# A change to a kernel

A Trainium2 kernel in raw Bass. Each change is traced through the code before it is run; then its result is given, and at the end why.

## The inputs

From the reference program:

~~~python
D_MODEL = 1024
BATCH = 1
SEQ = 512
DEPTH = 1
MEM_LEN = 256
SSM_WIDTH = 512
SSM_GROUP = 16
SSM_GROUPS = SSM_WIDTH // SSM_GROUP
SSM_STATE = 64
SSM_DT_MIN = 1e-3
SSM_DT_MAX = 1e-1
SSM_EIG_CLIP = -1e-4
N_HEADS = 16
N_KV_HEADS = 4
HEAD_DIM = 64
GQA_GROUP = N_HEADS // N_KV_HEADS
CMP_BLOCK = 32
CMP_STRIDE = 16
CMP_HIDDEN = 256
SLC_BLOCK = 64
SLC_TOP_N = 8
WINDOW = 512
Q_BLOCK = 64
SEL_BIG = 1e9
X_HEADS = 4
X_HEAD_DIM = D_MODEL // X_HEADS
D_FF = 256 * ((8 * D_MODEL + 3 * 256 - 1) // (3 * 256))
DEEPNORM_ALPHA = (2.0 * DEPTH) ** 0.25
DEEPNORM_BETA = (8.0 * DEPTH) ** -0.25
LN_EPS = 1e-5
Q_WIDTH = N_HEADS * HEAD_DIM
KV_WIDTH = 2 * N_KV_HEADS * HEAD_DIM
IN_SPLITS = (SSM_WIDTH, Q_WIDTH, KV_WIDTH, KV_WIDTH, KV_WIDTH, 3 * N_HEADS, 2 * D_MODEL)
IN_WIDTH = sum(IN_SPLITS)
kernel_name = "hybrid_s5_nsa_deepnorm_layer"
~~~

The reference program's inputs, by name, type and shape:

~~~text
x: float32 [1, 512, 1024]
mem: float32 [1, 256, 1024]
ln_emb_g: float32 [1024]
ln_emb_b: float32 [1024]
w_in: float32 [1, 1024, 5168]
ssm_a_re: float32 [1, 32, 64]
ssm_a_im: float32 [1, 32, 64]
ssm_b_re: float32 [1, 32, 64, 16]
ssm_b_im: float32 [1, 32, 64, 16]
ssm_c_re: float32 [1, 32, 16, 64]
ssm_c_im: float32 [1, 32, 16, 64]
ssm_d: float32 [1, 512]
ssm_log_dt: float32 [1, 32]
ssm_w_glu: float32 [1, 512, 512]
ssm_b_glu: float32 [1, 512]
ssm_w_out: float32 [1, 512, 1024]
cmp_pos: float32 [1, 2, 32, 64]
cmp_w1: float32 [1, 2, 2048, 256]
cmp_b1: float32 [1, 2, 256]
cmp_w2: float32 [1, 2, 256, 64]
nsa_w_out: float32 [1, 1024, 1024]
w_out: float32 [1, 1024, 1024]
ln1_g: float32 [1, 1024]
ln1_b: float32 [1, 1024]
xattn_w_q: float32 [1, 1024, 1024]
xattn_w_kv: float32 [1, 1024, 2048]
xattn_w_o: float32 [1, 1024, 1024]
ln2_g: float32 [1, 1024]
ln2_b: float32 [1, 1024]
ffn_w_in: float32 [1, 1024, 5632]
ffn_w_out: float32 [1, 2816, 1024]
ln3_g: float32 [1, 1024]
ln3_b: float32 [1, 1024]
~~~

## The kernel

This version passes the check below. Parts that the changes do not touch are left out, as marked.

~~~python
import math
from contextlib import ExitStack
import concourse.bass as bass
from concourse import mybir
ALU = mybir.AluOpType
ACT = mybir.ActivationFunctionType
AX = mybir.AxisListType
F32 = mybir.dt.float32
F32R = mybir.dt.float32r
P = 128
D = 1024
T = 512
KT = D // P
MEM = 256
NG, GC, NS = 32, 16, 64
NGP = NG // 2
CH = 8
NCH = T // CH
NH, NKV, HD = 16, 4, 64
NCMP = 31
DFF = 2816
KF = DFF // P
XH = 4
ALPHA = 2.0 ** 0.25
EPS = 1e-5
MASKED = -1e30
MAX_FLOOR = -1e25
SLOPES = [2.0 ** (-8.0 * (h + 1) / NH) for h in range(NH)]
TWO_PI = 2 * math.pi
PI_A = 6.28125
PI_B = 0.0019340515136719
PI_C = TWO_PI - PI_A - PI_B
ROUND = 1.5 * 2.0 ** 23
C_U, C_Q, C_KVC, C_KVS, C_KVW, C_GN, C_GM = 0, 512, 1536, 2048, 2560, 3072, 3120
STAGES = [("u", 4), ("kvc", 4), ("q", 8), ("k", 4), ("gmixa", 4), ("glu", 2), ("gmixb", 4), ("sso", 4), ("v", 4),
          ("gmixc", 8), ("nsa", 8), ("wx", 16),
          ("xv", 8), ("xq", 8), ("xo", 8), ("fin", 2 * KF), ("fout", KF)]
BLOCKS = {}
UNITS = 4 * NH * 2
SCORE_BANKS = (0, 1, 6)
XSCORE_BANKS, XTURN = (2, 3, 0, 1), 3
DELTA_BANK = (0, 5)
TURN, PV = 8, 10
RING = 10
O_STEP = 11
CMP_SCORE, CMP_EXP, CMP_SUM, CMP_TURN, CMP_COPY = 16, 19, 21, 25, 26
def unit(u):
    return 4 * (u // 16 % 2) + u % 16 // 4, u // 2 % 2, u % 2, 3 - u // 32
_at = 0
for _n, _c in STAGES:
    BLOCKS[_n] = _at
    _at += _c
NBLOCKS = _at
def build(nc, I, out):
    KB = 1024
    BASE = 16512
    RG = 72 * KB
    RX = 104 * KB
    RC = 202 * KB
    def at(name, shape, off, dt=F32):
        return nc.alloc_sbuf_tensor_at(name, shape, dt, offset=BASE + int(off))
    wraw = [at(f"wraw{r}", [P, 1024], r * 4 * KB) for r in range(4)]
    wlo = [at(f"wlo{r}", [P, 1024], r * 4 * KB, F32R) for r in range(4)]
    whi = [at(f"whi{s}", [P, 1024], (16 + s * 4) * KB, F32R) for s in range(2)]
    whi_ffn = whi + [at(f"whi_ffn{s}", [P, 1024], RX + (82 + 4 * s) * KB, F32R) for s in range(2)]
    hF = at("hF", [P, KT, T], 24 * KB)
    hHi = at("hHi", [P, KT, T], 40 * KB, F32R)
    hLo = at("hLo", [P, KT, T], 56 * KB, F32R)
    G = at("G", [P, 2 * KT, T], RX)
    ident = at("ident", [P, P], RC)
    mean_w = at("mean_w", [P, P], RC + 512)
    alpha_w = at("alpha_w", [P, P], RC + 512)
    vecT = at("vecT", [P, 72], RC + 1024)
    ET = at("ET", [P, 2, 8, NGP], RC + 1536)
    gates = at("gates", [P, 4, 3 * NH], RC + 3072)
    cdist = at("cdist", [P, 4, 32], RC + 3840)
    c2 = RC + 4352
    slope_row = at("slope_row", [P, NH], c2)
    qscale = at("qscale", [P, 8], c2 + 1248)
    posT = at("posT", [P, 2, 16], c2 + 64)
    hidb = at("hidb", [P, 4], c2 + 192)
    Dcol = at("Dcol", [P, NG], c2 + 224)
    nmax = at("nmax", [P, 8], c2 + 352)
    sums = at("sums", [P, 2, 3, NH], c2 + 384)
    cmax = at("cmax", [P, NH], c2 + 768)
    wcmp = at("wcmp", [P, NH], c2 + 832)
# ... lines 87 to 100 left out
    LP = at("LP", [P, 2, 8, NGP], RG + 24 * KB)
    LD = at("LD", [P, 2, 8, NGP], RG + 25 * KB)
    FP = at("FP", [P, 2, 8, NGP], RG + 26 * KB)
# ... lines 104 to 113 left out
    H = at("H", [P, 2, NGP, NCH + 1], RX + 48 * KB)
    Ptmp = at("Ptmp", [P, NGP, CH, GC], RX + 48 * KB)
    UT = at("UT", [P, NG, NCH], RX + 57 * KB)
# ... lines 117 to 132 left out
    VA = at("VA", [P, 4, 512], RX + 32 * KB)
# ... lines 134 to 175 left out
    with ctx:
        def sem(name):
            return ctx.enter_context(nc.semaphore(name))
        bank = [ctx.enter_context(nc.psum_tensor(f"bank{i}", [P, 512], F32)) for i in range(8)]
        w_landed = [sem(f"w_landed{r}") for r in range(4)]
        w_hi_ready, w_lo_ready, w_used = sem("w_hi_ready"), sem("w_lo_ready"), sem("w_used")
        tile_act, tile_dve = sem("tile_act"), sem("tile_dve")
        hhi_ready, hlo_ready = sem("hhi_ready"), sem("hlo_ready")
# ... lines 184 to 230 left out
        ssum_ready = sem("ssum_ready")
        half_ready, shift_ready, delta_sum, delta_ready, dsq_ready, ctr_ready = (
            sem("half_ready"), sem("shift_ready"), sem("delta_sum"), sem("delta_ready"), sem("dsq_ready"),
            sem("ctr_ready"))
        sg_ready, sf_ready, shi_ready, slo_ready, fout_done = (
            sem("sg_ready"), sem("sf_ready"), sem("shi_ready"), sem("slo_ready"), sem("fout_done"))
        alpha_ready, row3_landed = sem("alpha_ready"), sem("row3_landed")
        var3_ready, sd3_ready, rstd3_ready, norm3_done = (
            sem("var3_ready"), sem("sd3_ready"), sem("rstd3_ready"), sem("norm3_done"))
        out_ready, out_stored = [sem("out_ready0"), sem("out_ready1")], sem("out_stored")
        block = ctx.enter_context(nc.Block())
        w_in, wX = I["w_in"][0], {k: I[k][0] for k in (
            "ssm_w_glu", "ssm_w_out", "nsa_w_out", "w_out", "xattn_w_q", "xattn_w_kv", "xattn_w_o",
            "ffn_w_in", "ffn_w_out")}
        def rows(w):
            return w.rearrange("(k p) n -> p k n", p=P)
        TA = {"kvc": 2, "q": 6, "k": 14, "gmixa": 18, "gmixb": 22, "gmixc": 26}
        TA_END = 34
        TD = {"sso": 2, "nsa": 10, "wx": 18, "xq": 34, "xo": 42, "fout": 50}
        GM = {"gmixa": 0, "gmixb": 4, "gmixc": 8}
        def hi_of(c):
            return whi_ffn[c % 4] if c >= BLOCKS["fin"] else whi[c % 2]
        def at_step(i, times, c):
            return c if i is None else i * times + c
        @block.sync
        def _(sp_):
            for a in range(4):
                sp_.dma_start(xtok[:, a, :], I["x"][0, a * P:(a + 1) * P, :]).then_inc(x_landed[a], 16)
            def load(c, i, dst, src):
                if i is not None or c >= 4:
                    sp_.wait_ge(w_used, at_step(i, 4, c - 3))
                for half in range(2):
                    sp_.dma_start(dst[half], src[half]).then_inc(w_landed[c % 4], 16)
            def by_k(c, src):
                nk = src.shape[1]
                dst = wraw[c % 4][:, :].rearrange("p (k n) -> p k n", k=nk)
                return [dst[:, 0:nk // 2], dst[:, nk // 2:nk]], [src[:, 0:nk // 2], src[:, nk // 2:nk]]
            def column_tile(c, i, w, c0):
                load(c, i, *by_k(c, rows(w)[:, :, bass.ds(c0, P)]))
            def row_tile(c, i, w, r0, c0):
                dst = [wraw[c % 4][:, 512 * e:512 * e + 512] for e in range(2)]
                load(c, i, dst, [w[bass.ds(r0, P), c0 + 512 * e:c0 + 512 * e + 512] for e in range(2)])
            def column_tiles(name, w, c0, tiles=None):
                b0 = BLOCKS[name]
                if tiles is None and dict(STAGES)[name] == 8:
                    with sp_.Fori(0, 2) as i:
                        for j in range(4):
                            column_tile(b0 + j, i, w, i * (4 * P) + (P * j + c0))
                else:
                    for t in tiles or range(dict(STAGES)[name]):
                        column_tile(b0 + t, None, w, P * t + c0)
            def row_tiles(name, w, c0):
                b0, count = BLOCKS[name], dict(STAGES)[name]
                with sp_.Fori(0, count // 4) as i:
                    for j in range(4):
                        row_tile(b0 + j, i, w, i * (4 * P) + P * j, c0)
                for t in range(count // 4 * 4, count):
                    row_tile(b0 + t, None, w, P * t, c0)
            def u_block(b):
                c = BLOCKS["u"] + b
                load(c, None, *by_k(c, rows(w_in)[:, 2 * b:2 * b + 2, C_U:C_U + 512]))
# ... lines 292 to 346 left out
            column_tiles("gmixc", w_in, C_GM + 8 * P, tiles=(2, 3, 4, 5, 6, 7))
            column_tiles("nsa", wX["nsa_w_out"], 0)
            for t in range(KT):
                column_tile(BLOCKS["wx"] + 2 * t, None, wX["w_out"], P * t)
                column_tile(BLOCKS["wx"] + 2 * t + 1, None, wX["xattn_w_kv"], P * t)
            row_tiles("xv", wX["xattn_w_kv"], D)
            column_tiles("xq", wX["xattn_w_q"], 0)
            column_tiles("xo", wX["xattn_w_o"], 0)
            with sp_.Fori(0, KF // 2) as i:
                for j in range(4):
                    column_tile(BLOCKS["fin"] + j, i, wX["ffn_w_in"], i * (2 * P) + (P * (j // 2) + DFF * (j % 2)))
            row_tiles("fout", wX["ffn_w_out"], 0)
            for a in range(4):
                for half in range(2):
                    sp_.wait_ge(out_ready[half], a + 1)
                    c = slice(512 * half, 512 * half + 512)
                    sp_.dma_start(out[0, a * P:(a + 1) * P, c], otok[a][:, c]).then_inc(out_stored, 16)
            sp_.wait_ge(out_stored, 8 * 16)
        @block.scalar
        def _(act):
            for r0, name in ((0, "ln_emb_g"), (8, "ln_emb_b"), (16, "ln1_g"), (24, "ln1_b"), (32, "ln2_g"),
                             (40, "ln2_b"), (48, "ln3_g"), (56, "ln3_b")):
                v = I[name] if name.startswith("ln_emb") else I[name][0]
                act.dma_start(vrows[r0:r0 + 8, :], v.rearrange("(k p) -> k p", p=P)).then_inc(vec_landed, 16)
            act.dma_start(vrows[64:68, :], I["ssm_b_glu"][0].rearrange("(k p) -> k p", p=P)).then_inc(vec_landed, 16)
            act.dma_start(vrows[68:72, :], I["cmp_b1"][0].rearrange("z (k p) -> (z k) p", p=P)).then_inc(vec_landed, 16)
            act.dma_start(dl[:, :], I["ssm_d"][0].rearrange("(g c) -> g c", c=GC)).then_inc(vec_landed, 16)
            act.dma_start(posl[:, :, :], I["cmp_pos"][0].rearrange("z (r q) d -> r z (q d)", q=2)).then_inc(
                vec_landed, 16)
            def split(c, i=None):
                act.wait_ge(w_landed[c % 4], at_step(i, 32, c // 4 * 32 + 32))
                if i is not None or c >= 2:
                    act.wait_ge(w_used, at_step(i, 4, c - 3 if c >= BLOCKS["fin"] else c - 1))
                act.activation(hi_of(c)[:, :], wraw[c % 4][:, :], ACT.Copy).then_inc(w_hi_ready, 1)
            def split_ahead(name):
                b0 = BLOCKS[name] + 1
                with act.Fori(0, dict(STAGES)[name] // 4) as i:
                    for j in range(4):
                        split(b0 + j, i)
            def square(n, m):
                act.wait_ge(xc_ready, KT * (n - 1) + m + 1)
                if m >= 4:
                    act.wait_ge(ssum_ready, 6 * (n - 1) + max(m - 4, 1))
                act.activation(sq[m % 4][:, :], xc[:, m, :], ACT.Square).then_inc(sq_ready, 1)
            def delta_square(n):
                act.wait_ge(delta_ready, n)
                act.activation(hsum[:, :], bank[DELTA_BANK[n - 1]][:, :], ACT.Square).then_inc(dsq_ready, 1)
            def deviation(n):
                act.wait_ge(var_ready, n)
                act.activation(rstd[:, :], rstd[:, :], ACT.Sqrt).then_inc(sd_ready, 1)
            def o_hi(a, g):
                a.wait_ge(pv_done, 16 * (g + 1))
                a.activation(hHi[:, 4 * (g % 2):4 * (g % 2) + 4, (3 - g // 2) * P:(4 - g // 2) * P],
                             bank[4 + g % 2][:, :].rearrange("p (k n) -> p k n", k=4), ACT.Copy).then_inc(ohi_ready, 1)
            def xo_hi(a, h):
                for dt in range(2):
                    a.wait_ge(xo_done, 2 * h + dt + 1)
                    a.activation(xoHi[:, 2 * h + dt, :], bank[6 + dt][:, :], ACT.Copy).then_inc(xohi_ready, 1)
            def h_hi(a, n, m, col):
                a.wait_ge(nrm_ready, KT * (n - 1) + m + 1)
                a.activation(hHi[:, m, :], xc[:, m, :], ACT.Identity, scale=vecT[:, col + m:col + m + 1],
                             bias=vecT[:, col + 8 + m:col + 9 + m]).then_inc(hhi_ready, 1)
                a.activation(hF[:, m, :], xc[:, m, :], ACT.Identity, scale=vecT[:, col + m:col + m + 1],
                             bias=vecT[:, col + 8 + m:col + 9 + m]).then_inc(hf_ready, 1)
            act.wait_ge(var0_ready, 1)
            act.activation(rinv[:, :], rinv[:, :], ACT.Sqrt).then_inc(sd0_ready, 1)
            split(0)
            act.wait_ge(par_landed, 48)
            act.activation(araw[2][:, :, :], ldt[:, :, None].to_broadcast([NGP, 2, NS]), ACT.Exp).then_inc(dt_ready, 1)
            for k in range(KT):
                act.wait_ge(hf0_ready, k + 1)
                act.activation(hHi[:, k, :], hF[:, k, :], ACT.Copy).then_inc(hhi_ready, 1)
                if k == 3:
                    split(1)
            for ri in range(2):
                act.wait_ge(ct_turned, ri + 1)
# ... lines 423 to 427 left out
            act.activation(sp["er"][:, :], sp["er"][:, :], ACT.Exp).then_inc(mag_ready, 1)
            split(2)
            act.wait_ge(angle_ready, 1)
            act.activation(sp["s"][:, :], sp["th"][:, :], ACT.Sin).then_inc(sin_ready, 1)
            act.activation(sp["s2"][:, :], sp["th"][:, :], ACT.Sin, scale=0.5).then_inc(sin_ready, 1)
            for c in range(3, 6):
                split(c)
            act.wait_ge(w_used, BLOCKS["u"] + 4)
            for r in range(4):
                act.activation(U1[:, :, r, :], bank[2 + r][:, :].rearrange("p (g c) -> p g c", g=NG), ACT.Copy).then_inc(
                    u1_ready, 1)
            def key_tile(name, t, row, scale=None):
                c = BLOCKS[name] + t
                split(c + 2)
                act.wait_ge(w_used, c + 1)
                if scale is None:
                    act.activation(kqT[:, row + t, :], bank[t % 2][:, :], ACT.Copy).then_inc(tile_act, 1)
                else:
                    act.activation(kqT[:, row + t, :], bank[t % 2][:, :], ACT.Identity, scale=scale).then_inc(tile_act, 1)
            def gate_tile(name, t):
                c = BLOCKS[name] + t
                split(c + 2)
                act.wait_ge(w_used, c + 1)
                act.activation(G[:, GM[name] + t, :], bank[t % 2][:, :], ACT.Sigmoid).then_inc(tile_act, 1)
            for t in range(4):
# ... lines 453 to 480 left out
            for t in range(1, 4):
                gate_tile("gmixa", t)
            split(BLOCKS["glu"] + 2)
            split(BLOCKS["glu"] + 3)
            act.wait_ge(vec_ready, 1)
            act.wait_ge(w_used, BLOCKS["glu"] + 2)
            for m in range(4):
                act.activation(yF[:, m, :], bank[2 + m][:, :], ACT.Sigmoid, bias=vecT[:, 64 + m:65 + m]).then_inc(glu_sig, 1)
# ... lines 489 to 494 left out
            for b in range(4):
                split(BLOCKS["sso"] + b + 2)
            for b in range(4):
                split(BLOCKS["v"] + b + 2)
            act.wait_ge(gate_done, 1)
            act.activation(gateT, bank[6][0:3 * NH, :], ACT.Sigmoid).then_inc(gate_sig, 1)
            for j in range(4):
                act.wait_ge(hidb_ready, j + 1)
                src = bank[2 + j][:, 0:NKV * NCMP].rearrange("p (h n) -> p h n", h=NKV)
                if j < 2:
                    dst = hidK[:, j, :, 0:NCMP]
                else:
                    dst, src = hidV[:, j - 2, :, :, 0:NCMP], src[:, :, None, :].to_broadcast([P, NKV, 4, NCMP])
                act.activation(dst, src, ACT.Gelu_apprx_tanh, bias=hidb[:, j:j + 1]).then_inc(hid_ready, 1)
            gate_tile("gmixc", 0)
            gate_tile("gmixc", 1)
            def compressed_exp(qi):
                act.wait_ge(tc_ready, qi + 1)
                act.activation(Tc[:, :, :], Tc[:, :, :], ACT.Exp).then_inc(pc_ready, 1)
            compressed_exp(0)
            for t in range(2, 8):
                c = BLOCKS["gmixc"] + t
                if t < 7:
                    split(c + 2)
                act.wait_ge(w_used, c + 1)
                act.activation(G[:, GM["gmixc"] + t, :], bank[t % 2][:, :], ACT.Sigmoid).then_inc(tile_act, 1)
            for u in range(UNITS + PV):
# ... lines 522 to 525 left out
                    act.activation(Sr[u % RING][:, 0:n], Sr[u % RING][:, 0:n], ACT.Exp, bias=nmax[:, u % 8:u % 8 + 1],
                                   scale=-1.0, accum_out=sums[:, qi % 2, 1 + br, h:h + 1]).then_inc(exp_done, 1)
                if u % 32 == CMP_EXP and u // 32 < 3:
                    compressed_exp(u // 32 + 1)
                v = u - TURN
                if 0 <= v < UNITS and v % 2 == 1:
                    n = P * (unit(v)[3] + 1)
                    act.wait_ge(turned, v + 1)
                    if v >= 4:
                        act.wait_ge(pv_done, v - 3)
                    act.activation(PTr[v % 4][:, 0:n], bank[3][:, 0:n], ACT.Copy).then_inc(turned_act, 1)
                if u % 16 == O_STEP and u > 16:
                    o_hi(act, (u // 16) - 1)
            o_hi(act, 7)
            act.dma_start(memF[:, :, :], I["mem"][0].rearrange("(a p) n -> p a n", p=P)).then_inc(mem_landed, 16)
            for stage in ("nsa", "wx"):
                if stage == "wx":
                    for j in range(4):
                        act.wait_ge(mem_turned, j + 1)
                        act.activation(memHi[:, 2 * j:2 * j + 2, :], bank[2 + j][:, :].rearrange(
                            "p (k n) -> p k n", k=2), ACT.Copy).then_inc(memhi_ready, 1)
                    for j in range(16):
                        split(BLOCKS["wx"] + 1 + j)
                        for m in {10: (0, 1, 2, 3), 12: (4, 5), 14: (6,), 15: (7,)}.get(j, ()):
                            square(1, m)
                else:
                    for t in range(KT + 1):
                        if t < KT:
                            split(BLOCKS["nsa"] + t + 1)
                        if t >= 1:
                            act.wait_ge(mf_ready, t)
                            act.activation(mHi[:, t - 1, :], mF[(t - 1) % 2][:, :], ACT.Copy).then_inc(mhi_ready, 1)
            delta_square(1)
            deviation(1)
            for b in range(8):
                split(BLOCKS["xv"] + b + 1)
                if b < 4:
                    h_hi(act, 1, 2 * b, 16)
                    h_hi(act, 1, 2 * b + 1, 16)
            split_ahead("xq")
            for n in range(4 * XH):
                h, qi = n // 4, n % 4
                act.wait_ge(xmax_ready, n + 1)
                if n >= 4:
                    act.wait_ge(xt_done, n - 3)
                act.activation(xP[n % 4][:, :], bank[XSCORE_BANKS[n % 4]][:, 0:MEM], ACT.Exp, bias=xmax[:, n % 4:n % 4 + 1],
                               accum_out=xsum[:, n % 4:n % 4 + 1]).then_inc(xexp_done, 1)
                if qi == 3 and h >= 1:
                    xo_hi(act, h - 1)
            xo_hi(act, XH - 1)
            for t in range(8):
                split(BLOCKS["xo"] + t + 1)
                if t == 7:
                    split(BLOCKS["fin"] + 1)
                for m in {5: (0, 1, 2, 3), 6: (4, 5), 7: (6, 7)}.get(t, ()):
                    square(2, m)
            delta_square(2)
            deviation(2)
            split(BLOCKS["fin"] + 2)
            for m in range(KT):
                h_hi(act, 2, m, 32)
            for i, name in enumerate(("ln3_g", "ln3_b")):
                act.dma_start(row3[i][:, :], I[name][0:1, :].to_broadcast([P, D])).then_inc(row3_landed, 16)
            b0 = BLOCKS["fin"]
            def gate_split(i, t):
                split(b0 + 2 * t + 3, i)
            def hidden_hi(i, t, which):
                act.wait_ge(sf_ready, i * 2 + (t + 3))
                act.activation(sHi[:, i * 2 + t, :], sF[which][:, :], ACT.Copy).then_inc(shi_ready, 1)
            def silu(i, t):
                split(b0 + 2 * t + 4, i)
                act.wait_ge(w_used, at_step(i, 4, b0 + 2 * t + 1))
                act.wait_ge(sf_ready, at_step(i, 2, t + 1))
                act.activation(sg[t][:, :], bank[2 * t][:, :], ACT.Silu).then_inc(sg_ready, 1)
            gate_split(None, 0)
            silu(None, 0)
            gate_split(None, 1)
            hidden_hi(0, 0, 0)
            silu(None, 1)
            with act.Fori(1, KF // 2) as i:
# ... lines 606 to 610 left out
            for c in range(BLOCKS["fout"] + 3, NBLOCKS):
                split(c)
            def scale_row(a):
                act.wait_ge(rstd3_ready, a + 1)
                act.activation(otok[a][:, 0:512], otok[a][:, 0:512], ACT.Identity, scale=sd3[:, a:a + 1]).then_inc(
                    norm3_done, 1)
# ... lines 617 to 623 left out
        def _(pool):
            steps = [0]
            def link(ins):
                steps[0] += 1
                ins.then_inc(pool_step, 1)
                pool.wait_ge(pool_step, steps[0])
# ... lines 630 to 635 left out
            link(pool.affine_select(out=cdist[:, :, :], in_=cdist[:, :, :], compare_op=ALU.is_ge, fill=MASKED, base=-31,
                                    pattern=[[P, 4], [-16, 32]], channel_multiplier=1))
            def lo(c, i=None):
                pool.wait_ge(w_hi_ready, at_step(i, 4, c + 1))
                pool.tensor_tensor(wlo[c % 4][:, :], wraw[c % 4][:, :], hi_of(c)[:, :].bitcast(F32),
                                   ALU.subtract).then_inc(w_lo_ready, 1)
            def lo_range(first, end):
                with pool.Fori(0, (end - first) // 4) as i:
                    for j in range(4):
                        lo(first + j, i)
                for c in range(end - (end - first) % 4, end):
                    lo(c)
            def h_lo(m, count):
                pool.wait_ge(hhi_ready, count + m + 1)
                if count:
                    pool.wait_ge(hf_ready, count - KT + m + 1)
                pool.tensor_tensor(hLo[:, m, :], hF[:, m, :], hHi[:, m, :].bitcast(F32), ALU.subtract).then_inc(
                    hlo_ready, 1)
            lo(0)
            h_lo(0, 0)
            h_lo(1, 0)
            for b in range(1, 4):
                h_lo(2 * b, 0)
                h_lo(2 * b + 1, 0)
                lo(b)
            pool.wait_ge(h0_turned, KT)
            pool.memset(Mst[:, 0:CH - 1, :, :], 0.0).then_inc(m_zero, 1)
            lo_range(4, BLOCKS["gmixc"] + 2)
            pool.wait_ge(hid_done, 4)
            link(pool.iota(dist[:, :], [[1, T]], base=P - T, channel_multiplier=-1, allow_small_or_imprecise_dtypes=True))
            pool.affine_select(out=dist[:, :], in_=dist[:, :], compare_op=ALU.is_ge, fill=MASKED, base=T - P,
                               pattern=[[-1, T]], channel_multiplier=1).then_inc(dist_ready, 1)
            lo_range(BLOCKS["gmixc"] + 2, BLOCKS["nsa"] + 1)
            for u in range(UNITS):
                m, br, e, qi = unit(u)
                h, n = 2 * m + e, P * (qi + 1)
                pool.wait_ge(winv_ready, u // 2 + 1)
                pool.tensor_scalar(Sr[u % RING][:, 0:n], Sr[u % RING][:, 0:n], winv[:, u // 2 % 4, e:e + 1],
                                   gates[:, qi, 3 * h + 1 + br:3 * h + 2 + br], ALU.mult, ALU.mult).then_inc(scaled, 1)
            lo(BLOCKS["nsa"] + 1)
            lo_range(BLOCKS["nsa"] + 2, BLOCKS["fin"])
            lo(BLOCKS["fin"])
            lo(BLOCKS["fin"] + 1)
            lo(BLOCKS["fin"] + 2)
            for m in range(KT):
                h_lo(m, 16)
            lo(BLOCKS["fin"] + 3)
            lo_range(BLOCKS["fin"] + 4, NBLOCKS)
            for a in range(4):
                pool.wait_ge(norm3_done, a + 1)
                pool.tensor_tensor(otok[a][:, 0:512], otok[a][:, 0:512], row3[1][:, 0:512], ALU.add).then_inc(
                    out_ready[0], 1)
        @block.vector
        def _(dve):
            steps = [0]
            def link(ins):
                steps[0] += 1
                ins.then_inc(dve_step, 1)
                dve.wait_ge(dve_step, steps[0])
            def tt(o, a, b, op):
                return dve.tensor_tensor(o, a, b, op)
            dve.memset(nmax[:, :], 0.0).then_inc(tile_act, 2)
            dve.memset(cmax[:, :], 0.0).then_inc(tile_dve, 2)
# ... lines 699 to 760 left out
            def cmul(dst, d0, n, a, a0, y):
                x = [a[:, ri, a0:a0 + n, :] for ri in range(2)]
                y = [part[:, None, :].to_broadcast([P, n, NGP]) for part in y]
                tt(cm[0][:, 0:n, :], x[0], y[0], ALU.mult)
                tt(cm[1][:, 0:n, :], x[1], y[1], ALU.mult)
                tt(cm[2][:, 0:n, :], x[0], y[1], ALU.mult)
                link(tt(cm[3][:, 0:n, :], x[1], y[0], ALU.mult))
                tt(dst[:, 0, d0:d0 + n, :], cm[0][:, 0:n, :], cm[1][:, 0:n, :], ALU.subtract)
                link(tt(dst[:, 1, d0:d0 + n, :], cm[2][:, 0:n, :], cm[3][:, 0:n, :], ALU.add))
            def power(t, i):
                return t[:, 0, i, :], t[:, 1, i, :]
# ... lines 772 to 822 left out
            def advance(c1, c0, n, e):
                def col(c):
                    return H[:, :, :, c:c + 8 * (n - 1) + 1:8]
                cur, prev = col(c1), col(c0)
                er = ET[:, 0, e, :][:, None, :, None].to_broadcast([P, 2, NGP, n])
                ei = ET[:, 1, e, :][:, :, None].to_broadcast([P, NGP, n])
                tt(st1[:, :, :, 0:n], prev, er, ALU.mult)
                tt(st2[:, 0, :, 0:n], prev[:, 1], ei, ALU.mult)
                link(tt(st2[:, 1, :, 0:n], prev[:, 0], ei, ALU.mult))
                link(tt(cur, cur, st1[:, :, :, 0:n], ALU.add))
                tt(cur[:, 0], cur[:, 0], st2[:, 0, :, 0:n], ALU.subtract)
                link(tt(cur[:, 1], cur[:, 1], st2[:, 1, :, 0:n], ALU.add))
# ... lines 835 to 868 left out
            for t in range(KT):
                if t % 2:
                    dve.wait_ge(w_used, BLOCKS["sso"] + t // 2 + 1)
                else:
                    dve.wait_ge(sso_tile, t // 2 + 1)
# ... lines 874 to 879 left out
            dve.tensor_copy(Xc[:, :, NKV, 0:32:2], posT[:, :, :]).then_inc(pos_ready, 1)
            dve.wait_ge(w_used, BLOCKS["v"] + 4)
            for a in range(4):
                dve.tensor_copy(VA[:, a, :], bank[2 + a][:, :]).then_inc(v_ready, 1)
# ... lines 884 to 905 left out
            def o_lo(g):
                dve.wait_ge(ohi_ready, g + 1)
                dst = slice(4 * (g % 2), 4 * (g % 2) + 4), slice((3 - g // 2) * P, (4 - g // 2) * P)
                tt(hLo[:, dst[0], dst[1]], bank[4 + g % 2][:, :].rearrange("p (k n) -> p k n", k=4),
                   hHi[:, dst[0], dst[1]].bitcast(F32), ALU.subtract).then_inc(olo_ready, 1)
            def compressed_scores(qi):
                dve.wait_ge(cscore_done, qi + 1)
                if qi >= 1:
                    dve.wait_ge(cturned, qi)
                link(tt(Tc[:, :, :], bank[7][:, :].rearrange("p (h n) -> p h n", h=NH),
                        cdist[:, 3 - qi, None, :].to_broadcast([P, NH, 32]), ALU.add))
                link(dve.tensor_reduce(cmax[:, :], Tc[:, :, :], AX.X, ALU.max))
                link(dve.tensor_scalar(cmax[:, :], cmax[:, :], MAX_FLOOR, None, ALU.max))
                link(tt(Tc[:, :, :], Tc[:, :, :], cmax[:, :, None].to_broadcast([P, NH, 32]), ALU.subtract))
                tt(Tc[:, :, :], Tc[:, :, :], slope_row[:, :, None].to_broadcast([P, NH, 32]), ALU.mult).then_inc(
                    tc_ready, 1)
            def compressed_sums(qi):
                dve.wait_ge(pc_ready, qi + 1)
                link(dve.tensor_reduce(wcmp[:, :], Tc[:, :, :], AX.X, ALU.add))
                link(dve.tensor_scalar(wcmp[:, :], wcmp[:, :], 1e-30, None, ALU.max))
                link(dve.reciprocal(wcmp[:, :], wcmp[:, :]))
                if qi == 0:
                    dve.wait_ge(gate_ready, 1)
                link(tt(wcmp[:, :], wcmp[:, :], gates[:, 3 - qi, 0:3 * NH:3], ALU.mult))
                tt(Tc[:, :, :], Tc[:, :, :], wcmp[:, :, None].to_broadcast([P, NH, 32]), ALU.mult).then_inc(csum_ready, 1)
            def compressed_copy(qi):
                dve.wait_ge(cturned, qi + 1)
                if qi >= 2:
                    dve.wait_ge(pv_done, 32 * (qi - 1))
                dve.tensor_copy(PTc[qi % 2][:, :, :], bank[7][:, :].rearrange("p (h n) -> p h n", h=NKV)).then_inc(ptc_ready, 1)
# ... lines 936 to 974 left out
            with dve.Fori(0, 4) as i:
                for s in range(2):
                    dve.wait_ge(w_used, i * 2 + (b0 + s + 1))
                    tt(mF[s][:, :], bank[s][:, :], G[:, i * 2 + (s + KT), :], ALU.mult).then_inc(tile_dve, 1)
                    dve.wait_ge(tile_dve, i * 2 + (TD["nsa"] + s + 1))
                    tt(mF[s][:, :], mF[s][:, :], G[:, i * 2 + s, :], ALU.add).then_inc(mf_ready, 1)
                    dve.wait_ge(mhi_ready, i * 2 + (s + 1))
# ... lines 982 to 987 left out
            def residual(n, t, c, after):
                dve.wait_ge(w_used, c + 1)
                dve.scalar_tensor_tensor(out=hF[:, t, :], in0=hF[:, t, :], scalar=ALPHA, in1=bank[t % 2][:, :],
                                         op0=ALU.mult, op1=ALU.add).then_inc(tile_dve, 1)
                three, six = 3 * (n - 1), 6 * (n - 1)
                if t in (1, 2, 3):
                    dve.wait_ge(tile_dve, after)
                    if t >= 2:
                        dve.wait_ge(half_ready, three + t - 1)
                    tt(hsum[:, :], hsum[:, :] if t >= 2 else hF[:, 0, :], hF[:, t, :], ALU.add).then_inc(half_ready, 1)
                if t == 4:
                    dve.wait_ge(shift_ready, n)
# ... lines 1000 to 1004 left out
                if t >= 5:
                    dve.wait_ge(xc_ready, KT * (n - 1) + t + 1)
                    if t >= 6:
                        dve.wait_ge(delta_sum, three + t - 5)
                    tt(hsum[:, :], hsum[:, :] if t >= 6 else xc[:, 4, :], xc[:, t, :], ALU.add).then_inc(delta_sum, 1)
                for m in {5: (1, 2, 3), 6: (4, 5, 6)}.get(t, ()):
                    dve.wait_ge(sq_ready, KT * (n - 1) + m + 1)
                    if m >= 2:
                        dve.wait_ge(ssum_ready, six + m - 1)
                    tt(ssum[:, :], ssum[:, :] if m >= 2 else sq[0][:, :], sq[m % 4][:, :], ALU.add).then_inc(ssum_ready, 1)
            def shifted(m):
                dve.scalar_tensor_tensor(out=xc[:, m, :], in0=bank[6][:, :], scalar=-2.0, in1=hF[:, m, :],
                                         op0=ALU.mult, op1=ALU.add).then_inc(xc_ready, 1)
            def normalize(n, between):
                def recentre(m):
                    tt(xc[:, m, :], xc[:, m, :], bank[DELTA_BANK[n - 1]][:, :], ALU.subtract).then_inc(ctr_ready, 1)
# ... lines 1021 to 1034 left out
            def stream_lo(m):
                dve.wait_ge(hf_ready, m + 1)
                dve.wait_ge(hhi_ready, KT + m + 1)
                tt(hLo[:, m, :], hF[:, m, :], hHi[:, m, :].bitcast(F32), ALU.subtract).then_inc(hlo_ready, 1)
            b0 = BLOCKS["wx"]
            for t in range(KT):
                residual(1, t, b0 + 2 * t, TD["wx"] + 2 * t + 1)
                dve.wait_ge(w_used, b0 + 2 * t + 2)
                dve.tensor_copy(kxT[:, t, :], bank[2 + t % 2][:, 0:MEM]).then_inc(tile_dve, 1)
            normalize(1, lambda m: stream_lo(m - 2) if m >= 2 else None)
            for m in (6, 7):
                stream_lo(m)
            dve.wait_ge(w_used, BLOCKS["xv"] + 8)
            for a in range(2):
                for half in range(2):
# ... lines 1050 to 1052 left out
            with dve.Fori(0, 4) as i:
                for s in range(2):
                    dve.wait_ge(w_used, i * 2 + (b0 + s + 1))
                    dve.tensor_scalar(qx[:, i * 2 + s, :], bank[s][:, :], (D // XH) ** -0.5, None, ALU.mult).then_inc(
                        tile_dve, 1)
            def xo_lo(h):
                for dt in range(2):
                    dve.wait_ge(xohi_ready, 2 * h + dt + 1)
                    tt(xoLo[:, 2 * h + dt, :], bank[6 + dt][:, :], xoHi[:, 2 * h + dt, :].bitcast(F32),
                       ALU.subtract).then_inc(xolo_ready, 1)
            NX = 4 * XH
            for n in range(NX + XTURN + 1):
# ... lines 1065 to 1082 left out
                if n % 4 == 3 and n >= 7:
                    xo_lo(n // 4 - 1)
            b0 = BLOCKS["xo"]
            for t in range(KT):
                residual(2, t, b0 + t, TD["xo"] + t + 1)
            normalize(2, lambda m: None)
            dve.tensor_scalar(alpha_w[:, :], ident[:, :], ALPHA, None, ALU.mult).then_inc(alpha_ready, 1)
            b0 = BLOCKS["fin"]
            with dve.Fori(0, KF // 2) as i:
                for t in range(2):
                    dve.wait_ge(w_used, i * 4 + (b0 + 2 * t + 2))
                    dve.wait_ge(sg_ready, i * 2 + (t + 1))
                    tt(sF[t][:, :], sg[t][:, :], bank[2 * t + 1][:, :], ALU.mult).then_inc(sf_ready, 1)
# ... lines 1096 to 1110 left out
                link(last)
                dve.wait_ge(sd3_ready, a + 1)
                dve.reciprocal(sd3[:, a:a + 1], sd3[:, a:a + 1]).then_inc(rstd3_ready, 1)
                dve.wait_ge(rstd3_ready, a + 1)
                second = otok[a][:, 512:1024]
                dve.scalar_tensor_tensor(out=second, in0=second, scalar=sd3[:, a:a + 1], in1=row3[1][:, 512:1024],
                                         op0=ALU.mult, op1=ALU.add).then_inc(out_ready[1], 1)
        @block.tensor
        def _(pe):
            def mm(o, w, a, start, stop):
                return pe.matmul(o, w, a, start=start, stop=stop)
            def mm3(o, w_hi, w_lo, a_hi, a_lo, start, stop):
                mm(o, w_hi, a_hi, start, False)
                mm(o, w_hi, a_lo, False, False)
                return mm(o, w_lo, a_hi, False, stop)
            def dense_tile(c, bk, a_hi, a_lo, i=None, n=T, made=None):
                pe.wait_ge(w_lo_ready, at_step(i, 4, c + 1))
                for k in range(KT):
                    if made:
                        pe.wait_ge(*made(k))
                    w = slice(P * k, P * k + P)
                    last = mm3(bank[bk][:, 0:n], whi[c % 2][:, w], wlo[c % 4][:, w], a_hi[:, k, :], a_lo[:, k, :],
                               k == 0, k == KT - 1)
                last.then_inc(w_used, 1)
            def tile_stage(name, a_hi, a_lo, freed, base, n=T, made=None, after={}):
                b0, count = BLOCKS[name], dict(STAGES)[name]
                def tile(i, t):
                    pe.wait_ge(freed, at_step(i, 4, base + t - 1))
                    dense_tile(b0 + t, t % 2, a_hi, a_lo, i, n, made if t == 0 else None)
                if after:
                    for t in range(count):
                        tile(None, t)
                        if t in after:
                            after[t]()
                else:
                    with pe.Fori(0, count // 4) as i:
                        for t in range(4):
                            tile(i, t)
            def front_tile(name, t):
                pe.wait_ge(tile_act, TA[name] + t - 1)
                dense_tile(BLOCKS[name] + t, t % 2, hHi, hLo)
            pe.wait_ge(ident_ready, 1)
            pe.wait_ge(vec_landed, 16 * 12)
# ... lines 1154 to 1181 left out
            for b in range(4):
                hi, lo = whi[(BLOCKS["u"] + b) % 2], wlo[(BLOCKS["u"] + b) % 4]
                pe.wait_ge(w_lo_ready, BLOCKS["u"] + b + 1)
                for kk in range(2):
# ... lines 1186 to 1188 left out
                    for r in range(4):
                        a_hi, a_lo = hHi[:, k, r:T:4], hLo[:, k, r:T:4]
                        last = mm3(bank[2 + r][:, :], a_hi, a_lo, hi[:, w], lo[:, w], k == 0, k == KT - 1)
                last.then_inc(w_used, 1)
            pe.wait_ge(ct_ready, 2)
            for t in range(4):
# ... lines 1195 to 1236 left out
                def y_out(gp, e):
                    return bank[2 + 2 * (q % 2) + e][64 * e:64 * e + 64, P * (gp % 4):P * (gp % 4) + P]
# ... lines 1239 to 1258 left out
            for b in range(2):
                hi, lo = whi[(BLOCKS["glu"] + b) % 2], wlo[(BLOCKS["glu"] + b) % 4]
                pe.wait_ge(w_lo_ready, BLOCKS["glu"] + b + 1)
                for kk in range(2):
                    for m in range(4):
                        w = slice(512 * kk + P * m, 512 * kk + P * m + P)
                        k = 2 * b + kk
                        last = mm3(bank[2 + m][:, :], hi[:, w], lo[:, w], gHi[:, k, :], gLo[:, k, :],
                                   k == 0, k == 3)
                last.then_inc(w_used, 1)
            for t in range(4):
                front_tile("gmixb", t)
            pe.wait_ge(ylo_ready, 4)
            pe.wait_ge(tile_act, TA["gmixb"] + 4)
            for t in range(KT):
# ... lines 1274 to 1278 left out
                for k in range(4):
                    w = slice(256 * k + P * (t % 2), 256 * k + P * (t % 2) + P)
                    last = mm3(bank[t % 2][:, :], hi[:, w], lo[:, w], yHi[:, k, :], yLo[:, k, :], k == 0, k == 3)
                last.then_inc(w_used if t % 2 else sso_tile, 1)
            for b in range(4):
                hi, lo = whi[(BLOCKS["v"] + b) % 2], wlo[(BLOCKS["v"] + b) % 4]
                pe.wait_ge(w_lo_ready, BLOCKS["v"] + b + 1)
                for kk in range(2):
                    k = 2 * b + kk
                    w = slice(512 * kk, 512 * kk + 512)
                    for a in range(4):
                        tok = slice(P * a, P * a + P)
                        last = mm3(bank[2 + a][:, :], hHi[:, k, tok], hLo[:, k, tok], hi[:, w], lo[:, w],
                                   k == 0, k == KT - 1)
                last.then_inc(w_used, 1)
            pe.wait_ge(wg_landed, 16)
            for k in range(KT):
# ... lines 1296 to 1326 left out
            def compressed_scores(qi):
                if qi >= 1:
                    pe.wait_ge(ptc_ready, qi)
                for m in range(8):
                    last = mm(bank[7][:, 64 * m:64 * m + 64], qT[:, m, P * (3 - qi):P * (3 - qi) + P], kcT[:, m // 2, :, :], True, True)
                last.then_inc(cscore_done, 1)
            def compressed_turn(qi):
                pe.wait_ge(csum_ready, qi + 1)
                for kv in range(NKV):
                    last = pe.transpose(bank[7][:, P * kv:P * kv + P], Tc[:, 4 * kv:4 * kv + 4, :].rearrange(
                        "p h n -> p (h n)"), ident[:, :])
                last.then_inc(cturned, 1)
# ... lines 1339 to 1348 left out
            for u in range(UNITS + PV):
# ... lines 1350 to 1363 left out
                if 0 <= v < UNITS:
                    qi = unit(v)[3]
                    pe.wait_ge(scaled, v + 1)
                    if v >= 2:
                        pe.wait_ge(turned_act if v % 2 else turned_dve, v // 2)
                    for kt in range(qi + 1):
                        last = pe.transpose(bank[2 + v % 2][:, P * kt:P * kt + P], Sr[v % RING][:, P * kt:P * kt + P],
# ... lines 1371 to 1373 left out
                if 0 <= w < UNITS and w % 2 == 1:
# ... lines 1375 to 1390 left out
                    last.then_inc(pv_done, 2)
            tile_stage("nsa", hHi, hLo, tile_dve, TD["nsa"], made=lambda k: (olo_ready, 7 + k // 4))
            pe.wait_ge(mem_landed, 16)
            for j in range(4):
# ... lines 1395 to 1400 left out
            def shift(n):
                pe.wait_ge(pool_const, 1)
                pe.wait_ge(half_ready, 3 * n)
                mm(bank[6][:, :], mean_w[:, :], hsum[:, :], True, True).then_inc(shift_ready, 1)
            def variance(n):
                pe.wait_ge(ssum_ready, 6 * n)
                mm(bank[7][:, :], mean_w[:, :], ssum[:, :], True, False)
                pe.wait_ge(delta_sum, 3 * n)
                mm(bank[DELTA_BANK[n - 1]][:, :], mean_w[:, :], hsum[:, :], True, True).then_inc(delta_ready, 1)
                pe.wait_ge(sq_ready, KT * n)
                mm(bank[7][:, :], mean_w[:, :], sq[3][:, :], False, True).then_inc(var_done, 1)
            b0 = BLOCKS["wx"]
            for t in range(KT):
                pe.wait_ge(tile_dve, TD["wx"] + (2 * t - 3 if t >= 2 else t - 1))
                dense_tile(b0 + 2 * t, t % 2, mHi, mLo, made=(lambda k: (mlo_ready, k + 1)) if t == 0 else None)
                if t == 4:
                    shift(1)
                if t >= 2:
                    pe.wait_ge(tile_dve, TD["wx"] + 2 * t - 2)
                else:
                    pe.wait_ge(memlo_ready, 4)
                dense_tile(b0 + 2 * t + 1, 2 + t % 2, memHi, memLo, n=MEM)
            variance(1)
            pe.wait_ge(tile_dve, TD["xq"])
            for k in range(KT):
                hi, lo = whi[(BLOCKS["xv"] + k) % 2], wlo[(BLOCKS["xv"] + k) % 4]
                pe.wait_ge(w_lo_ready, BLOCKS["xv"] + k + 1)
                for a in range(2):
                    tok = slice(P * a, P * a + P)
                    for half in range(2):
                        w = slice(512 * half, 512 * half + 512)
                        last = mm3(bank[2 + 2 * a + half][:, :], memHi[:, k, tok], memLo[:, k, tok], hi[:, w],
                                   lo[:, w], k == 0, k == KT - 1)
                last.then_inc(w_used, 1)
            pe.wait_ge(ctr_ready, KT)
            tile_stage("xq", hHi, hLo, tile_dve, TD["xq"], made=lambda k: (hlo_ready, KT + k + 1))
            pe.wait_ge(xv_ready, 1)
            pe.wait_ge(tile_dve, TD["xo"])
            NX = 4 * XH
            for n in range(NX + XTURN + 1):
                if n < NX:
                    h, qi = n // 4, n % 4
                    if n >= 4:
                        pe.wait_ge(xexp_done, n - 3)
                    for kk in range(2):
                        last = mm(bank[XSCORE_BANKS[n % 4]][:, 0:MEM], qx[:, 2 * h + kk, P * qi:P * qi + P], kxT[:, 2 * h + kk, :],
                                  kk == 0, kk == 1)
# ... lines 1448 to 1457 left out
                if n % 4 == 3 and n >= 7:
# ... lines 1459 to 1463 left out
                    for dt in range(2):
# ... lines 1465 to 1467 left out
                        last.then_inc(xo_done, 1)
            tile_stage("xo", xoHi, xoLo, tile_dve, TD["xo"], made=lambda k: (xolo_ready, k + 1),
                       after={4: lambda: shift(2)})
            variance(2)
            b0 = BLOCKS["fin"]
            def gate_up(i, t):
                pe.wait_ge(sf_ready, i * 2 + (t + 1))
                for s in range(2):
                    c = b0 + 2 * t + s
                    pe.wait_ge(w_lo_ready, i * 4 + (c + 1))
                    for k in range(KT):
                        w = slice(P * k, P * k + P)
                        last = mm3(bank[2 * t + s][:, :], hi_of(c)[:, w], wlo[c % 4][:, w], hHi[:, k, :], hLo[:, k, :],
                                   k == 0, k == KT - 1)
                    last.then_inc(w_used, 1)
            for k in range(KT):
                w = slice(P * k, P * k + P)
                pe.wait_ge(hhi_ready, 2 * KT + k + 1)
                for s in range(2):
                    pe.wait_ge(w_lo_ready, b0 + s + 1)
                    mm(bank[s][:, :], hi_of(b0 + s)[:, w], hHi[:, k, :], k == 0, False)
                    mm(bank[s][:, :], wlo[(b0 + s) % 4][:, w], hHi[:, k, :], False, False)
            for s in range(2):
                for k in range(KT):
                    pe.wait_ge(hlo_ready, 2 * KT + k + 1)
                    last = mm(bank[s][:, :], hi_of(b0 + s)[:, P * k:P * k + P], hLo[:, k, :], False, k == KT - 1)
                last.then_inc(w_used, 1)
            gate_up(0, 1)
            with pe.Fori(1, KF // 2) as i:
# ... lines 1497 to 1509 left out
            def down(k, a, half, stop=False):
                c = b0 + k
                tok, w = slice(P * a, P * a + P), slice(512 * half, 512 * half + 512)
                return mm3(bank[2 * a + half][:, :], sHi[:, k, tok], sLo[:, k, tok], hi_of(c)[:, w], wlo[c % 4][:, w],
                           False, stop)
            for k in range(KF - 2):
                pe.wait_ge(w_lo_ready, b0 + k + 1)
                for a in range(4):
                    for half in range(2):
                        last = down(k, a, half)
                last.then_inc(w_used, 1)
            pe.wait_ge(w_lo_ready, NBLOCKS)
            for a in range(4):
# ... lines 1523 to 1525 left out
_INS = ['x', 'mem', 'ln_emb_g', 'ln_emb_b', 'w_in', 'ssm_a_re', 'ssm_a_im', 'ssm_b_re', 'ssm_b_im', 'ssm_c_re',
# ... lines 1527 to 1529 left out
def kernel(**inputs):
# ... lines 1531 to 1535 left out
    for name in _INS:
        a = np.ascontiguousarray(inputs[name])
        arrays[f"in_{name}"] = a
        tensors[name] = nc.dram_tensor(f"in_{name}", a.shape, mybir.dt.from_np(a.dtype), kind="ExternalInput").ap()
    out = nc.dram_tensor("out_0", (1, T, D), F32, kind="ExternalOutput").ap()
# ... lines 1541 to 1544 left out
~~~

## The check

Each version is built for the chip and then run in the instruction-level simulator with its race detector on. The run must end, and the outputs must be finite and agree with the reference within bounds. A version can fail by a data race, a semaphore race, a deadlock, NaN or inf, wrong values, a read of memory that it has not written, or a refusal by the build. The simulator fills memory that was never written with NaN and refuses most reads of bytes that still belong to an earlier tile.

## Change 1, to the kernel above

~~~diff
--- before.py
+++ after.py
@@ -51,6 +51,7 @@
     BLOCKS[_n] = _at
     _at += _c
 NBLOCKS = _at
+FOUR_FROM = BLOCKS["wx"] + 2
 def build(nc, I, out):
     KB = 1024
     BASE = 16512
@@ -62,7 +63,7 @@
     wraw = [at(f"wraw{r}", [P, 1024], r * 4 * KB) for r in range(4)]
     wlo = [at(f"wlo{r}", [P, 1024], r * 4 * KB, F32R) for r in range(4)]
     whi = [at(f"whi{s}", [P, 1024], (16 + s * 4) * KB, F32R) for s in range(2)]
-    whi_ffn = whi + [at(f"whi_ffn{s}", [P, 1024], RX + (82 + 4 * s) * KB, F32R) for s in range(2)]
+    whi_late = whi + [at(f"whi{2 + s}", [P, 1024], RX + (74 + 4 * s) * KB, F32R) for s in range(2)]
     hF = at("hF", [P, KT, T], 24 * KB)
     hHi = at("hHi", [P, KT, T], 40 * KB, F32R)
     hLo = at("hLo", [P, KT, T], 56 * KB, F32R)
@@ -249,7 +250,7 @@
         TD = {"sso": 2, "nsa": 10, "wx": 18, "xq": 34, "xo": 42, "fout": 50}
         GM = {"gmixa": 0, "gmixb": 4, "gmixc": 8}
         def hi_of(c):
-            return whi_ffn[c % 4] if c >= BLOCKS["fin"] else whi[c % 2]
+            return whi_late[c % 4] if c >= FOUR_FROM else whi[c % 2]
         def at_step(i, times, c):
             return c if i is None else i * times + c
         @block.sync
@@ -376,10 +377,10 @@
             def split(c, i=None):
                 act.wait_ge(w_landed[c % 4], at_step(i, 32, c // 4 * 32 + 32))
                 if i is not None or c >= 2:
-                    act.wait_ge(w_used, at_step(i, 4, c - 3 if c >= BLOCKS["fin"] else c - 1))
+                    act.wait_ge(w_used, at_step(i, 4, c - 3 if c >= FOUR_FROM + 2 else c - 1))
                 act.activation(hi_of(c)[:, :], wraw[c % 4][:, :], ACT.Copy).then_inc(w_hi_ready, 1)
             def split_ahead(name):
-                b0 = BLOCKS[name] + 1
+                b0 = BLOCKS[name] + 3
                 with act.Fori(0, dict(STAGES)[name] // 4) as i:
                     for j in range(4):
                         split(b0 + j, i)
@@ -544,9 +545,11 @@
                         act.wait_ge(mem_turned, j + 1)
                         act.activation(memHi[:, 2 * j:2 * j + 2, :], bank[2 + j][:, :].rearrange(
                             "p (k n) -> p k n", k=2), ACT.Copy).then_inc(memhi_ready, 1)
-                    for j in range(16):
+                    for j in range(3):
                         split(BLOCKS["wx"] + 1 + j)
-                        for m in {10: (0, 1, 2, 3), 12: (4, 5), 14: (6,), 15: (7,)}.get(j, ()):
+                    for j in range(15):
+                        split(BLOCKS["wx"] + 4 + j)
+                        for m in {9: (0, 1, 2, 3), 11: (4, 5), 13: (6,), 14: (7,)}.get(j, ()):
                             square(1, m)
                 else:
                     for t in range(KT + 1):
@@ -558,7 +561,7 @@
             delta_square(1)
             deviation(1)
             for b in range(8):
-                split(BLOCKS["xv"] + b + 1)
+                split(BLOCKS["xv"] + b + 3)
                 if b < 4:
                     h_hi(act, 1, 2 * b, 16)
                     h_hi(act, 1, 2 * b + 1, 16)
@@ -574,14 +577,11 @@
                     xo_hi(act, h - 1)
             xo_hi(act, XH - 1)
             for t in range(8):
-                split(BLOCKS["xo"] + t + 1)
-                if t == 7:
-                    split(BLOCKS["fin"] + 1)
+                split(BLOCKS["xo"] + t + 3)
                 for m in {5: (0, 1, 2, 3), 6: (4, 5), 7: (6, 7)}.get(t, ()):
                     square(2, m)
             delta_square(2)
             deviation(2)
-            split(BLOCKS["fin"] + 2)
             for m in range(KT):
                 h_hi(act, 2, m, 32)
             for i, name in enumerate(("ln3_g", "ln3_b")):
@@ -673,7 +673,8 @@
                 pool.tensor_scalar(Sr[u % RING][:, 0:n], Sr[u % RING][:, 0:n], winv[:, u // 2 % 4, e:e + 1],
                                    gates[:, qi, 3 * h + 1 + br:3 * h + 2 + br], ALU.mult, ALU.mult).then_inc(scaled, 1)
             lo(BLOCKS["nsa"] + 1)
-            lo_range(BLOCKS["nsa"] + 2, BLOCKS["fin"])
+            lo_range(BLOCKS["nsa"] + 2, FOUR_FROM)
+            lo_range(FOUR_FROM, BLOCKS["fin"])
             lo(BLOCKS["fin"])
             lo(BLOCKS["fin"] + 1)
             lo(BLOCKS["fin"] + 2)
@@ -1129,7 +1130,7 @@
                     if made:
                         pe.wait_ge(*made(k))
                     w = slice(P * k, P * k + P)
-                    last = mm3(bank[bk][:, 0:n], whi[c % 2][:, w], wlo[c % 4][:, w], a_hi[:, k, :], a_lo[:, k, :],
+                    last = mm3(bank[bk][:, 0:n], hi_of(c)[:, w], wlo[c % 4][:, w], a_hi[:, k, :], a_lo[:, k, :],
                                k == 0, k == KT - 1)
                 last.then_inc(w_used, 1)
             def tile_stage(name, a_hi, a_lo, freed, base, n=T, made=None, after={}):
@@ -1423,7 +1424,7 @@
             variance(1)
             pe.wait_ge(tile_dve, TD["xq"])
             for k in range(KT):
-                hi, lo = whi[(BLOCKS["xv"] + k) % 2], wlo[(BLOCKS["xv"] + k) % 4]
+                hi, lo = hi_of(BLOCKS["xv"] + k), wlo[(BLOCKS["xv"] + k) % 4]
                 pe.wait_ge(w_lo_ready, BLOCKS["xv"] + k + 1)
                 for a in range(2):
                     tok = slice(P * a, P * a + P)
~~~

### Trace

1. The diff in order.
 - A new constant `FOUR_FROM = BLOCKS["wx"] + 2`.
 - `whi_ffn` becomes `whi_late`; its two extra 4 KiB buffers move from RX+82..90 KiB to RX+74..82 KiB.
 - `hi_of` switches from two to four buffers at `FOUR_FROM`.
 - `split` waits for `w_used` c-3 from `FOUR_FROM + 2`.
 - `split_ahead` starts at +3 instead of +1.
 - The ACT loops of wx, xv and xo issue splits two blocks further ahead, and two separate fin splits go.
 - Pool's `lo_range` is cut at `FOUR_FROM`.
 - PE's `dense_tile` and the xv loop read `hi_of`.

2. Block numbers from `STAGES`: u 0, kvc 4, q 8, k 16, gmixa 20, glu 24, gmixb 26, sso 30, v 34, gmixc 38, nsa 46, wx 54, xv 70, xq 78, xo 86, fin 94, fout 138, end 160. So `FOUR_FROM` is 56, a multiple of 4.

3. Does a split overwrite a hi buffer still in use? c=56 takes whi[0], last used by 54, and waits `w_used` 55. c=57 takes whi[1], last used by 55, and waits 56. c=58 and 59 take the new buffers and wait 55 and 56. c=60 takes whi[0], last used by 56, and waits 57. In the middle, c=81 takes whi[1], last used by 77, and waits 78. At the fin seam, 94 takes buffer 2, last used by 90, and waits 91; 97 takes whi[1] after 93 and waits 94. `w_used` n means PE finished block n-1, and the skill page on TensorE says matmuls complete in program order. PE also waited for `w_lo_ready`, so Pool's read of the old hi tile is over. Every reuse is ordered.

4. Is each block split once and in order? `w_hi_ready` is a plain count. The nsa loop gives 47..54. wx gives 55, 56, 57, then 58..72. xv gives 73..80. `split_ahead("xq")` gives 81..84 and 85..88. xo gives 89..96. Then `gate_split(None, 0)` is 97 and `silu(None, 0)` is 98. The removed fin splits were 95 and 96; both are now in the xo loop at t=6 and t=7. No block is doubled or missed.

5. Do loop-invariant buffers hold in the hardware loops? `split_ahead` has c = 81..84 statically, residues 1,2,3,0, and each trip adds 4 blocks. Its landed wait is `i * 32 + (c // 4 * 32 + 32)`: 672 for 81, and 704 on the second trip for block 85, which matches 85//4 = 21. Pool: `lo_range(48, 56)` is two trips over bases 48..51, all on whi[c % 2]; `lo_range(56, 94)` is nine trips covering 56..91, then 92 and 93 alone. One range from 48 would have kept the static two-buffer choice past 56; the cut prevents that.

6. Do PE readers agree? nsa in its loop has static blocks 46..49 and real ones up to 53, all two-buffer. wx is unrolled, so 54 and 55 read whi[0] and whi[1], and 58 reads buffer 2. xv uses `hi_of(BLOCKS["xv"] + k)`: 70 gives buffer 2. xq bases 78..81 are static with period 4. xo is unrolled because `after` is given. The readers of `whi[... % 2]` left in u, glu and v are below 56. fin and fout already used `hi_of` with the same residues.

7. Could the deeper lead deadlock through the squares? In wx, `split(67)` waits `w_used` 64 before squares 0..3; formerly 65 waited 64. `split(69)` waits 66, 71 waits 68, 72 waits 69; the old 67, 69 and 70 waited 66, 68 and 69. The weight loads also wait c-3: block 67 lands after `w_used` 64. These thresholds are unchanged.

8. In xv, `split(73)` waits 70, as 71 did, before `h_hi`. In xq, 88 waits 85, the same as 86 before. In xo, 94 waits 91 before squares 0..3, as 92 did; 95 waits 92. `split(96)` now waits 93 before squares 6 and 7, where formerly 92 sufficed. Does `w_used` 93 depend on those squares? It is xo tile 6. PE waits there for `tile_dve` 42+5 = 47, reached by `residual(2, 4, ...)`. The printed sum that needs square 6 is in `residual` at t=6, which itself starts at `w_used` 93. No loop closes.

9. Pool after xo: lo(94), lo(95), lo(96), then `h_lo`. lo(96) waits `w_hi_ready` 97, given at ACT's xo t=7, before `h_hi(act, 2, ...)`. PE fin starts need only lo of 94 and 95 and hHi. ACT's split of 97 waits 94, meaning xo tile 7, whose inputs do not involve these Pool steps. This progresses.

10. Who else owns RX+74..82 KiB? In bytes above BASE it is 178..186 KiB, below RC at 202 KiB. G ends at RX+32 and VA at RX+40. Ptmp is 16·8·16·4 = 8 KiB, so it ends at RX+56. H has 2·16·65·4 = 8320 bytes and ends near RX+56.2. UT takes 8 KiB, to RX+65. None reaches RX+74. The declarations of kxT, qx, memHi, mHi, xc, sHi and the rest are left out, so overlap there cannot be decided from the page.

11. How early is the first write? `split(58)` waits `w_used` 55, so nsa has finished and wx tile 0 has consumed mHi and mLo. All attention matmuls precede that on PE, and their inputs from Pool and DVE were waited for. Attention buffers under that range would be dead; only a buffer live in wx through fout would collide, and no printed line places one there.

12. Operand legality: the new tensors are F32R, [P, 1024], written by an ACT Copy, read by Pool through `bitcast(F32)` and by PE, like the old pair. Names whi2 and whi3 do not clash with whi0 and whi1. Each is written by `split` before `lo` or a matmul reads it.

13. Weighing: counts, buffer reuse and waits all agree. The riskiest access is `split(58)` writing RX+74 KiB; its wait for `w_used` 55 closes it against everything before wx, while later tenants are unprinted. No fault follows from the printed lines, so the forecast is a pass, with the unseen layout as the remaining doubt.

Verdict before the run: it passes the check (chance of passing: 76 in 100).

### Result

The version passed the check. It also gave the right result on a Trainium2 chip.

## Why change 1 passed

A near version failed with a data race:

~~~text
RaceCondition: Single-core race (core 0)
WRITE(whi0_57) without proper synchronization with prior op READ(whi0_57) which is Pool instruction #208, but this WRITE is only synchronized with Pool instructions through #206.
Prior Instruction I-2529 :  PL TensorTensor wait:S[w_hi_ready]>=R[Pool_tmp_2526] out=[dt.float32r@wlo2_55_set:[[1024, 128], [1, 1024]]] in=[dt.float32@wraw2_51_set:[[1024, 128], [1, 1024]], dt.float32@whi0_57_set:[[1024, 128], [1, 1024]]] op=AluOpType.subtract  update:S[w_lo_ready]++1
[cut]
~~~

From that version to this one:

~~~diff
--- before.py
+++ after.py
@@ -674,5 +674,6 @@
                                    gates[:, qi, 3 * h + 1 + br:3 * h + 2 + br], ALU.mult, ALU.mult).then_inc(scaled, 1)
             lo(BLOCKS["nsa"] + 1)
-            lo_range(BLOCKS["nsa"] + 2, BLOCKS["fin"])
+            lo_range(BLOCKS["nsa"] + 2, FOUR_FROM)
+            lo_range(FOUR_FROM, BLOCKS["fin"])
             lo(BLOCKS["fin"])
             lo(BLOCKS["fin"] + 1)
~~~

The easiest break is in Pool's hardware loop. `lo_range` calls `lo(first + j, i)`, and only the semaphore threshold gets `i`. `hi_of(c)` is evaluated once, for the first trip's `c`.

The near version used `lo_range(BLOCKS["nsa"] + 2, BLOCKS["fin"])`, that is 48 to 94: eleven trips with static blocks 48..51, all below `FOUR_FROM` = 56. Every trip therefore read `whi[c % 2]`, while ACT wrote block 58 into `whi_late[2]`.

The message names that instruction form: out wlo2, in wraw2 and whi0, so static c = 50. Its real block is likely 58. The unordered write is then likely `split(60)` into whi0, which waits for `w_used` 57. That covers Pool through `lo` of 56, and the message's #206 against #208 is the same distance of two blocks. The read would also have taken the wrong block's hi part (not run to a result).

The cut gives 48..55 in two trips on two buffers and 56..91 in nine trips on four, then 92 and 93. Since each trip adds 4 blocks and neither loop crosses 56, each static index names the right buffer on every trip. Block 58 then reads buffer 2, whose next write, block 62, waits for `w_used` 59. The rule comes from the code; the message confirms the missing order.

The trace in hindsight. The forecast was right. Step 5 decided it: "the cut prevents that" is the line by which the near version differs. Step 3's reuse waits recount correctly.

Step 11 has a false sentence: "All attention matmuls precede that on PE". Only the first attention's do. The cross-attention matmuls on `qx` and `kxT` come after stage xq, when `w_used` has reached 86. Its "wx tile 0 has consumed mHi and mLo" holds for tile 0 alone, as later wx tiles read both again.

Steps 10 and 11 rest on left-out declarations for the tenants of RX+74..82 KiB, and step 8 on a partly printed `residual`. The simulator pass, and separately the right result on the chip, settle that neither doubt became a failure in the runs made.

To carry over. When a change makes a buffer's choice depend on a block threshold, check every hardware loop whose buffer index is fixed while building: no loop may cross the threshold, and its step must be a multiple of the rotation on each side.
